# A change to a kernel

A Trainium2 kernel in Tile for eight cores. Each change is traced through the code before it is run; then its result is given, and at the end why.

## The inputs

From the reference program:

~~~python
D_MODEL = 1024
BATCH = 1
SEQ = 256
DEPTH = 1
GRID_W = 64
CTX_LEN = 256
EPS = 1e-6
GROUP_DIM = 64
CONV_GROUPS = 4
CONV_W = CONV_GROUPS * GROUP_DIM
CONV_K = 3
SGU_GROUPS = 4
SGU_W = SGU_GROUPS * GROUP_DIM
CHUNK = 128
NA_HEADS = 8
NA_HEAD_DIM = GROUP_DIM
NA_W = NA_HEADS * NA_HEAD_DIM
NA_KH = 8
NA_KW = 16
MIX_W = CONV_W + SGU_W + NA_W
IN_W = 3 * CONV_W + 2 * SGU_W + 3 * NA_W
PEER_HEADS = 8
PEER_NKEYS = 128
PEER_N = PEER_NKEYS * PEER_NKEYS
PEER_DKEY = 256
PEER_TOPK = 16
TOKEN_BLOCK = 128
kernel_name = "hybrid_conv_sgu_natten_peer_dit"
_drawn_inputs = setup_float32
def setup_float32(seed: int = 0) -> dict:
    key = jax.random.key(0)
    ks = jax.random.split(key, 21)
    D = D_MODEL
    def nrm(k, shape, s):
        return jax.random.normal(k, shape, jnp.float32) * s
    return {
        "x": nrm(ks[0], (BATCH, SEQ, D), 1.0),
        "c": nrm(ks[1], (BATCH, D), 1.0),
        "ctx": nrm(ks[2], (BATCH, CTX_LEN, D), 1.0),
        "c_ctx": nrm(ks[3], (D,), 1.0),
        "ada_w": nrm(ks[4], (DEPTH, D, 6 * D), 0.5 * D ** -0.5),
        "ada_b": nrm(ks[5], (DEPTH, 6 * D), 0.02),
        "norm1_g": 1.0 + nrm(ks[6], (DEPTH, D), 0.05),
        "w_in": nrm(ks[7], (DEPTH, D, IN_W), D ** -0.5),
        "conv_w": nrm(ks[8], (DEPTH, CONV_K, CONV_W), CONV_K ** -0.5),
        "sgu_w": nrm(ks[9], (DEPTH, SGU_GROUPS, CHUNK, CHUNK), CHUNK ** -0.5),
        "sgu_b": 1.0 + nrm(ks[10], (DEPTH, SGU_GROUPS, CHUNK), 0.1),
        "sgu_norm_g": 1.0 + nrm(ks[11], (DEPTH, SGU_W), 0.05),
        "na_rpb": nrm(ks[12], (DEPTH, NA_HEADS, 2 * NA_KH - 1, 2 * NA_KW - 1), 0.2),
        "out_norm_g": 1.0 + nrm(ks[13], (DEPTH, MIX_W), 0.05),
        "w_out": nrm(ks[14], (DEPTH, MIX_W, D), MIX_W ** -0.5),
        "norm2_g": 1.0 + nrm(ks[15], (DEPTH, D), 0.05),
        "peer_wq": nrm(ks[16], (DEPTH, D, PEER_HEADS * PEER_DKEY), D ** -0.5),
        "peer_subkeys": nrm(ks[17], (DEPTH, PEER_HEADS, 2, PEER_NKEYS, PEER_DKEY // 2), (PEER_DKEY // 2) ** -0.5),
        "peer_u": nrm(ks[18], (DEPTH, PEER_N, D), D ** -0.5),
        "peer_v": nrm(ks[19], (DEPTH, PEER_N, D), 0.5),
        "final_norm_g": 1.0 + nrm(ks[20], (D,), 0.05),
    }
def setup_float32(seed=0):
    import zlib
    import numpy as np
    out = dict(_drawn_inputs(seed))
    spreads = {}
    factors = {'sgu_b': 4.66, 'sgu_norm_g': 6.662, 'na_rpb': 4.662, 'out_norm_g': 2.932, 'norm2_g': 2.743}
    for name, (base, spread) in spreads.items():
        noise = np.random.default_rng([zlib.crc32(name.encode()), seed]).standard_normal(out[name].shape)
        drawn = base * np.exp(spread * noise) if base else spread * noise
        out[name] = __import__('jax').numpy.asarray(drawn.astype(out[name].dtype))
    for name, factor in factors.items():
        out[name] = (out[name] * factor).astype(out[name].dtype)
    return out
def setup_inputs():
    return {k: jnp.asarray(v).astype(jnp.bfloat16) for k, v in setup_float32(0).items()}
~~~

## The kernel

This version passes the check below. Parts that the changes do not touch are left out, as marked.

~~~python
import math
from contextlib import ExitStack
import ml_dtypes
import numpy as np
import concourse.bass as bass
from concourse import mybir
BF = mybir.dt.bfloat16
F32 = mybir.dt.float32
U16 = mybir.dt.uint16
A = mybir.AluOpType
AF = mybir.ActivationFunctionType
AX = mybir.AxisListType
ALL = ("core_a", "core_b", "hbm")
GRP = ("core_a", "core_b")
EPS = 1e-6
NEG = -1e30
def input_shard_spec():
    return {
        "peer_wq": (None, None, ALL),
        "peer_subkeys": (None, ALL, None, None, None),
        "peer_u": (None, ALL, None),
        "peer_v": (None, ALL, None),
# ... lines 23 to 31 left out
def _consts():
    p = np.arange(128)
    ident = np.eye(128)
    r2, cc = p // 64, p % 64
    exch = np.zeros((128, 128))
    exch[p, r2 * 64 + 63 - cc] = 1.0
    c = 63 - cc
    lo = np.clip(c - 8, 0, 48)
    kc = np.arange(64)
    mask = np.where((kc[None] >= lo[:, None]) & (kc[None] < lo[:, None] + 16), 0.0, -30000.0)
    sel = np.zeros((128, 2, 32))
    for t in range(2):
        sel[p, t, t * 16 + p % 16] = 1.0
    blk = (p[:, None] % 16 == p[None] % 16) * (1.0 / 1024)
    tab16 = np.zeros((2, 16, 16))
    tab16[0] = np.arange(16)[:, None] * 16
    tab16[1] = np.arange(16)[:, None]
    tab16 = np.broadcast_to(tab16.reshape(1, 512), (128, 512))
    iota = np.broadcast_to(p[None], (128, 128))
    first = np.concatenate([ident], 1)
    rest = np.concatenate([exch, mask, sel.reshape(128, 64), blk, tab16, iota], 1)
    return first.astype(ml_dtypes.bfloat16), rest.astype(ml_dtypes.bfloat16)
def kernel(tc, ins, outs):
    with ExitStack() as st:
        _body(tc, ins, outs, st)
def _body(tc, ins, outs, st):
    nc = tc.nc
    V, S, G, P = nc.vector, nc.scalar, nc.gpsimd, nc.tensor
    out = outs[0]
    sb = st.enter_context(tc.sbuf_pool(name="sb", bufs=1))
    ps = st.enter_context(tc.psum_pool(name="ps", bufs=1))
    cnt = [0]
    def tl(shape, dt=BF, name=None, tag=None):
        if tag:
            return sb.tile(shape, dt, name=name, tag=tag, bufs=1)
        return sb.tile(shape, dt, name=name)
    trn, acn = [0], [0]
    def trp(dt=BF, n=1024):
        cnt[0] += 1
        trn[0] += 1
        return ps.tile([128, n], dt, name=f"tr{cnt[0]}", tag=f"tr{trn[0] % 3}", bufs=1)
    def acc():
        cnt[0] += 1
        acn[0] += 1
        return ps.tile([128, 512], F32, name=f"ac{cnt[0]}", tag=f"acc{acn[0] % 4}", bufs=1)
    E = mybir.EngineType
    st.enter_context(tc.manual_schedule(engines={E.PE, E.Activation, E.DVE, E.Pool, E.SP}))
    c_first, c_rest = _consts()
    d_first = nc.inline_tensor(c_first, name="cfirst")
    d_rest = nc.inline_tensor(c_rest, name="crest")
    par_np = np.zeros((8, 2, 128))
    par_np[0::2, 0] = 1.0
    par_np[1::2, 1] = 1.0
    d_par = nc.inline_tensor(par_np.astype(ml_dtypes.bfloat16), name="cpar")
    d_oh = nc.inline_tensor(np.broadcast_to(np.eye(8)[:, None, :], (8, 128, 8)).astype(ml_dtypes.bfloat16), name="coh")
    LNEXP = "natural_log_exp_and_others"
    GELU = "gelu_apprx_tanh_and_others"
    hi = slice(64, 128)
    NCORES = [list(range(8))]
    e1s = tl([128, 32], F32, "e1s")
# ... lines 92 to 94 left out
    Y = tl([128, 256], name="Y")
# ... lines 96 to 100 left out
    x2r = tl([128, 8, 32], name="x2r")
    S.preload_act_table_set(LNEXP)
    ident = tl([128, 128], name="ident")
# ... lines 104 to 112 left out
    rpd = nc.dram_tensor("rpd", [15, 127], BF)
    V.memset(rowsB[:], 0.0)
    with nc.allow_non_contiguous_dma("256 single values, so the first chain needs no transpose"):
        nc.sync.dma_start(out=csT[:, 0:1], in_=ins["c"][0, :].unsqueeze(1))
        S.dma_start(out=csT[:, 1:2], in_=ins["c_ctx"][:].unsqueeze(1))
    nc.sync.dma_start(out=adaw[:, 0:2048], in_=ins["ada_w"][0, :, 0:2048])
    S.dma_start(out=ident[:], in_=d_first[:, :])
    S.dma_start(out=rpd[:, 48:79], in_=ins["na_rpb"][0, 0, :, :])
    for i in range(2):
        nc.sync.dma_start(out=xt[:, i, :], in_=ins["x"][0, i * 128:(i + 1) * 128, :])
    for i in range(2):
        nc.sync.dma_start(out=ct[:, i, :], in_=ins["ctx"][0, i * 128:(i + 1) * 128, :])
    G.dma_start(out=rowsA[0:48, :], in_=ins["ada_b"][0, :].rearrange("(b c) -> b c", c=128))
    G.dma_start(out=rowsA[48:56, :], in_=ins["norm1_g"][0, :].rearrange("(b c) -> b c", c=128))
    c1 = st.enter_context(ExitStack())
    cc = c1.enter_context(tc.collective(replica_groups=NCORES, shared_outs=[e1r[:], e1br[:], Yr[:], xar[:], sqr[:], x2r[:]], sems=8))
    sem = list(cc.sems)
    G.dma_start(out=rowsA[56:64, :], in_=ins["norm2_g"][0, :].rearrange("(b c) -> b c", c=128))
    G.dma_start(out=rowsB[1:4, 64:128], in_=ins["conv_w"][0, :, :])
    d_zero = nc.inline_tensor(np.zeros((15, 48), ml_dtypes.bfloat16), name="czero")
    for z in (0, 79):
        G.dma_start(out=rpd[:, z:z + 48], in_=d_zero[:, :])
    def gate(dma, after):
        tc.add_manual_dep(dma.ins, after.ins.name, mybir.DependencyInfo(mybir.DependencyClass.Sync, mybir.DependencyReason.DATA),
                          reason="keeps bulk loads behind an exchange")
    pid = nc.sync.partition_id()
    CA = 192
    crest = tl([128, c_rest.shape[1]], name="crest_sb")
    o = 0
    def cut(n):
        nonlocal o
        r = crest[:, o:o + n]
        o += n
        return r
    exch, mask, sel, blk, tab16, iotar = (cut(n) for n in (128, 64, 64, 128, 512, 128))
    wv = ins["w_in"][0, :, :].rearrange("(k p) c -> p k c", p=128)
    gid = pid // 2
    gpar = pid % 2
    cso = gid * 64 + gpar * 768
    epsc = tl([128, 1], F32, "epsc")
    V.memset(epsc[:], EPS)
    vk = tl([128, 4, 192], name="vk")
    scl = tl([128, 1], F32, "scl")
    bcol = tl([128, 1], F32, "bcol")
# ... lines 157 to 159 left out
    ones8 = tl([8, 128], name="ones8")
    V.memset(vk[:, :, 64:128], 1.0)
    V.memset(scl[0:64, :], 1.0)
    V.memset(scl[64:128, :], 1e-3)
    V.memset(bcol[0:64, :], 0.0)
    V.memset(bcol[64:128, :], EPS)
    V.memset(zp[:], 0.0)
    V.memset(ones[:], 1.0)
    V.memset(onec[:], 1.0)
    row1 = tl([128, 128], name="row1")
    bqs = tl([128, 256], name="bqs")
    V.memset(row1[:], 0.0)
    V.memset(row1[0:1, :], 1.0)
    V.memset(bqs[:], 0.0)
    onef = tl([128, 1], F32, "onef")
    V.memset(onef[:], 1.0)
    x2p = tl([128, 2, 8, 32], name="x2p")
    V.memset(x2p[:], 0.0)
    V.memset(ones8[:], 1.0)
    na1t = tl([128, 128], name="na1")
    ss1t = tl([128, 128], name="ss1")
    V.memset(na1t[:], 0.0)
    V.memset(na1t[:, 0:64], 1.0 / 64)
# ... lines 183 to 190 left out
    def warm(n):
        cnt[0] += 1
        fz = ps.tile([128, 128], F32, name=f"warm{cnt[0]}", tag="z", bufs=1)
        for _ in range(n):
            P.matmul(fz[:], lhsT=wz[:], rhs=wz[:], start=True, stop=True)
    ce = tl([128, 2], F32, "ce")
    S.activation(ce[:], csT[:], AF.Exp, scale=-1.0)
    V.tensor_scalar(ce[:], ce[:], 1.0, None, A.add)
    V.reciprocal(ce[:], ce[:])
    sT = tl([128, 2], name="sT")
    V.tensor_tensor(sT[:], csT[:], ce[:], A.mult)
    warm(12)
    pm = acc()
    for b_ in range(16):
        P.matmul(pm[:, 2 * b_:2 * b_ + 2], lhsT=adaw[:, b_ * 128:(b_ + 1) * 128], rhs=sT[:], start=True, stop=True)
    e1done = V.tensor_copy(e1s[:], pm[:, 0:32])
    inc = cc.remote_dma_broadcast_einops(e1r[:], e1s[:], remote_sem=sem[0], repeat="R p f -> S p R f")
    gate(nc.sync.dma_start(out=win[:, :, 0, :], in_=wv[:, :, bass.ds(pid * 64 + 1280, 64)]), e1done)
# ... lines 209 to 232 left out
    ut = tl([128, 16, 1024], name="ut")
    uv = ins["peer_u"][0, :, :].rearrange("(i j) d -> j i d", j=128)
    def uload(q, a, b_):
        return q.dma_start(out=ut[:, a:b_, :], in_=uv[:, a:b_, :])
# ... lines 237 to 239 left out
    G.dma_start(out=crest[:, 0:CA], in_=d_rest[:, 0:CA])
    cc.wait_inc(sem[0], inc, acquire=[e1r[:]])
    G.dma_start(out=sgw[:], in_=ins["sgu_w"][0, 0, :, :])
    G.dma_start(out=sgb[:], in_=ins["sgu_b"][0, 0:1, :])
    G.dma_start(out=sgg[:], in_=ins["sgu_norm_g"][0, :].partition_broadcast(128))
# ... lines 245 to 276 left out
    def xT(w, ka, pool):
        pt = pool()
        src = (xt, ct)[w]
        for kk in range(2):
            for i in range(2):
                P.matmul(pt[:, kk * 256 + i * 128:kk * 256 + (i + 1) * 128], lhsT=src[:, i, (ka + kk) * 128:(ka + kk + 1) * 128],
                         rhs=dgx[:, 2 * w + i, :], start=True, stop=True)
        return pt
    def xmod(pt, w, ka, eng):
        for kk in range(2):
            k = ka + kk
            src, dst = pt[:, kk * 256:(kk + 1) * 256], hT[:, k, w * 256:(w + 1) * 256]
            if eng == "v":
                r = V.tensor_scalar(dst, src, su[:, 8 + k, w:w + 1], su[:, k, w:w + 1], A.mult, A.add)
            else:
                r = S.activation(dst, src, AF.Identity, scale=su[:, 8 + k, w:w + 1], bias=su[:, k, w:w + 1])
        return r
    def proj(outp, cols_, k, w=0, first=0, last=7, **kw):
        P.matmul(outp, lhsT=cols_(k), rhs=hT[:, k, w * 256:(w + 1) * 256], start=(k == first), stop=(k == last), **kw)
# ... lines 296 to 298 left out
    prb = ps.tile([128, 8], BF, name="prb", tag="z", bufs=1)
# ... lines 300 to 304 left out
    def pq_(k, first=0, last=7):
        proj(pqk[:, 0:256], lambda k: win[:, k, 0:2, :], k, first=first, last=last)
# ... lines 307 to 335 left out
    prw = ps.tile([128, 128], BF, name="prw", tag="z", bufs=1)
# ... lines 337 to 343 left out
    def pg_():
        for k in range(8):
            proj(pg[:, 0:256], lambda k: win[:, k, 3:5, :], k)
    GC, GS = 0.044715, 2 * math.sqrt(2 / math.pi) * 0.044715
    def gelu_a(w, x):
        S.activation(w, x, AF.Square)
    def gelu_b(w, x):
        V.scalar_tensor_tensor(w, w, 1.0 / GC, x, A.add, A.mult)
# ... lines 352 to 354 left out
    def gelu_c(w):
        S.activation(w, w, AF.Exp, scale=-GS)
        S.activation(w, w, AF.Ln, bias=onef[:, 0:1])
        S.activation(w, w, AF.Exp, scale=-1.0)
# ... lines 359 to 383 left out
    def scores1(qt):
        pS = acc()
        pSs.append(pS)
        P.matmul(pS[:, 0:256], lhsT=qs[:, qt * 128:(qt + 1) * 128], rhs=ks[:, 0:256], start=True, stop=False)
        P.matmul(pS[:, 0:256], lhsT=exch, rhs=biasm[:, qt].rearrange("p a b -> p (a b)"), start=False, stop=True)
        P.matmul(pS[:, 256:512], lhsT=qs[:, qt * 128:(qt + 1) * 128], rhs=ks[:, 256:512], start=True, stop=True)
    def soft1(qt):
        V.tensor_reduce(nmx[:, qt:qt + 1], pSs[qt][:], AX.X, A.max, negate=True)
        S.activation(pr[:, qt, :], pSs[qt][:], AF.Exp, bias=nmx[:, qt:qt + 1])
# ... lines 393 to 401 left out
    skT = tl([128, 2, 128], name="skT")
# ... lines 403 to 405 left out
    def pT_(qt):
        pt = trp()
        for i in range(4):
            P.transpose(pt[:, i * 128:(i + 1) * 128], pr[:, qt, i * 128:(i + 1) * 128], ident[:])
        V.tensor_copy(pT[:, :, qt * 128:(qt + 1) * 128], pt[:, 0:512].rearrange("p (i t) -> p i t", i=4))
# ... lines 411 to 418 left out
    pT_(1)
    S.activation(svq[:], svq[:], AF.Ln, scale=1.0 / 64, bias=epsc[:, 0:1])
    S.activation(ug[hi, :], ug[hi, :], AF.Exp, scale=gsc[hi, 0:1], bias=gsc[hi, 1:2])
    S.activation(svq[:], svq[:], AF.Exp, scale=-0.5)
    S.activation(ug[hi, :], ug[hi, :], AF.Ln, bias=onef[hi, 0:1])
    S.activation(ug[hi, :], ug[hi, :], AF.Exp, scale=-1.0)
    V.tensor_tensor(zp[hi, 1:257], pv[hi, 0:256], s1c[hi, :], A.mult)
    pm2 = ps.tile([128, 32], F32, name="pm2", tag="z", bufs=1)
    for b_ in range(32):
        P.matmul(pm2[:, b_:b_ + 1], lhsT=adaw[:, (16 + b_) * 128:(17 + b_) * 128], rhs=sT[:, 0:1], start=True, stop=True)
    e1bdone = V.tensor_copy(e1bs[:], pm2[:, 0:32])
    incb = cc.remote_dma_broadcast_einops(e1br[:], e1bs[:], remote_sem=sem[1], repeat="R p f -> S p R f")
    for i in range(2):
        V.scalar_tensor_tensor(vk[:, i, 128:192], vg[:, i, :], svq[:, i:i + 1], sggp[:], A.mult, A.mult)
    pO = acc()
    for i in range(4):
        P.matmul(pO[:, 0:256], lhsT=vk[:, i, 0:128], rhs=pT[:, i, :], start=(i == 0), stop=(i == 3))
    pmx = ps.tile([128, 512], F32, name="pmx", tag="z", bufs=1)
    V.tensor_tensor(gt[hi, :], pg[hi, 0:256], ug[hi, :], A.mult)
    for j in range(3):
        P.matmul(pmx[:, 0:256], lhsT=dg[hi, j, :], rhs=zp[hi, j:j + 256], start=(j == 0), stop=False, skip_group_check=True)
    for i in range(2):
        P.matmul(pmx[:, i * 128:(i + 1) * 128], lhsT=vk[:, i, 64:192], rhs=sgwT[:], start=False, stop=False, skip_group_check=True)
        P.matmul(pmx[:, i * 128:(i + 1) * 128], lhsT=ones[:], rhs=sgbp[:], start=False, stop=True, skip_group_check=True)
    ysel = tl([128, 256], F32, "ysel", tag="b5")
    V.tensor_tensor(ysel[hi, :], pmx[hi, 0:256], gt[hi, :], A.mult)
    sqn = tl([128, 256], name="sqn")
    sqc = tl([128, 256], name="sqc")
    S.activation(sqn[:], pO[:, 0:256], AF.Square, scale=scl[:, 0:1])
    def utrans(i, ev=None):
        pu = trp()
        for k in range(8):
            P.transpose(pu[:, k * 128:(k + 1) * 128], ut[:, i, k * 128:(k + 1) * 128], ident[:])
        return ev(ut[:, i, :], pu[:]) if ev else pu
    psk = trp()
    for p in range(2):
        P.transpose(psk[:, 256 + p * 128:256 + (p + 1) * 128], xo[:, p, :], ident[:])
    for p in range(2):
        P.transpose(psk[:, p * 128:(p + 1) * 128], sk[:, p, :], ident[:])
    S.copy(skT[:].rearrange("p a b -> p (a b)"), psk[:, 0:256])
    S.activation(sqc[hi, :], ysel[hi, :], AF.Square)
    V.tensor_copy(ysel[0:64, :], pO[0:64, 0:256])
    V.tensor_copy(xoT[:].rearrange("p (t s q) -> p t q s", t=2, s=8), psk[:, 256:512].rearrange("p (t q s) -> p t q s", t=2, s=8))
    utrans(0, V.tensor_copy)
    pms = acc()
    P.matmul(pms[:, 0:256], lhsT=na1, rhs=sqn[:], start=True, stop=False)
    P.matmul(pms[:, 0:256], lhsT=ss1[hi, :], rhs=sqc[hi, :], start=False, stop=True)
    rs = tl([128, 256], F32, "rs", tag="b4")
    S.activation(rs[:], pms[:, 0:256], AF.Ln, bias=bcol[:, 0:1])
    S.activation(rs[:], rs[:], AF.Exp, scale=-0.5)
    g2r = tl([128, 1024], name="g2r", tag="pr")
    pgrs = []
    def g2rows():
        for h in range(2):
            pgr = acc()
            for k in range(4):
                P.matmul(pgr[:, k * 128:(k + 1) * 128], lhsT=g2b[:, 4 * h + k:4 * h + k + 1].to_broadcast([128, 128]), rhs=ident[:],
                         start=True, stop=True)
            pgrs.append(pgr)
    incy = []
    for t in range(2):
        tv = [z[:, t * 128:(t + 1) * 128].rearrange("p (q s) -> p q s", s=8) for z in (ysel, rs)]
        ydone = V.scalar_tensor_tensor(Y[:, t * 128:(t + 1) * 128].rearrange("p (s q) -> p q s", s=8), tv[0], cb[:, 0:1], tv[1], A.mult, A.mult)
        incy.append(cc.remote_dma_broadcast_einops(Yr[:, t], Y[:, t * 128:(t + 1) * 128], remote_sem=sem[2 + t], repeat="R p f -> S p R f"))
    gate(uload(nc.sync, 4, 5), e1bdone)
    nc.sync.dma_start(out=wq[:], in_=ins["peer_wq"][0, :, :].rearrange("(k p) c -> p k c", p=128))
    gate(uload(nc.sync, 5, 6), ydone)
    uload(nc.sync, 6, 7)
    cc.wait_inc(sem[1], incb, acquire=[e1br[:]])
    sv = tl([128, 32], F32, "sv")
    V.tensor_reduce(sv[:], e1br[:].rearrange("p r f -> p f r"), AX.X, A.add)
    V.tensor_tensor(sv[:, 0:16], sv[:, 0:16], cols[:, 16:32], A.add)
    V.tensor_tensor(sv[:, 16:24], sv[:, 16:24], b1p[:, 8:16], A.add)
    V.tensor_tensor(sv[:, 24:32], sv[:, 24:32], cols[:, 40:48], A.add)
    V.tensor_tensor(sv[:, 16:24], sv[:, 16:24], cols[:, 56:64], A.mult)
    g2b = tl([128, 8], name="g2b")
    h2T = tl([128, 8, 258], name="h2T")
    V.tensor_copy(h2T[:, :, 256:257], sv[:, 8:16].unsqueeze(2))
    V.tensor_copy(g2b[:], sv[:, 24:32])
    g1c = tl([128, 1], F32, "g1c")
    A2c = tl([128, 1], F32, "A2c")
    gA = tl([128, 1], F32, "gA")
    V.tensor_tensor_reduce(junk2[:, 0:8], sv[:, 0:8], oh8[:], 1.0, 0.0, A.mult, A.add, g1c[:, 0:1])
    V.tensor_tensor_reduce(junk2[:, 0:8], sv[:, 16:24], oh8[:], 1.0, 0.0, A.mult, A.add, A2c[:, 0:1])
    V.tensor_tensor(gA[:], g1c[:], A2c[:], A.mult)
    cc.wait_inc(sem[2], incy[0], acquire=[Yr[:, 0]])
    cc.wait_inc(sem[3], incy[1], acquire=[Yr[:, 1]])
    xoA = tl([128, 256], F32, "xoA", tag="ixx")
    V.tensor_scalar(xoA[:], xoT[:], A2c[:, 0:1], None, A.mult)
    utrans(1, S.copy)
    utrans(2, S.copy)
    utrans(3, S.copy)
    pu4 = utrans(4)
    x2 = tl([128, 256], F32, "x2")
    sq2 = tl([128, 256], name="sq2")
    psq = ps.tile([128, 256], F32, name="psq", tag="z", bufs=1)
    inca = []
    for t in range(2):
        tt = slice(t * 128, t * 128 + 128)
        po = acc()
        for k in range(8):
            P.matmul(po[:, 0:128], lhsT=wo[:, k, :], rhs=Yr[:, t, k, :], start=(k == 0), stop=(k == 7))
        V.scalar_tensor_tensor(x2[:, tt], po[:, 0:128], g1c[:, 0:1], xoT[:, tt], A.mult, A.add)
        S.activation(sq2[:, tt], x2[:, tt], AF.Square)
        V.scalar_tensor_tensor(xas[:, t], po[:, 0:128], gA[:, 0:1], xoA[:, tt], A.mult, A.add)
        if t == 1:
            g2rows()
        inca.append(cc.remote_dma_broadcast_einops(xar[:, t], xas[:, t], remote_sem=sem[4 + t], repeat="R p f -> S p R f"))
    pbq = trp(F32, 512)
    for p in range(2):
        for k in range(8):
            P.matmul(pbq[:, p:p + 1], lhsT=wq[:, k, p * 128:(p + 1) * 128], rhs=h2T[:, k, 256:257], start=(k == 0), stop=(k == 7))
    bq = tl([128, 2], name="bq")
    V.tensor_copy(bq[:], pbq[:, 0:2])
    V.tensor_copy(ut[:, 4, :], pu4[:])
    V.tensor_copy(g2r[:, 0:512], pgrs[0][:])
    P.matmul(psq[0:1, 0:256], lhsT=onec[:], rhs=sq2[:], start=True, stop=True)
    sqdone = S.copy(sqs[:], psq[0:1, 0:256])
    for p in range(2):
        P.matmul(pbq[0:1, 256 + p * 128:256 + (p + 1) * 128], lhsT=bq[:, p:p + 1], rhs=skT[:, p, :], start=True, stop=True)
    S.copy(bqs[0:1, :], pbq[0:1, 256:512])
    utrans(5, V.tensor_copy)
    utrans(6, V.tensor_copy)
    S.copy(g2r[:, 512:1024], pgrs[1][:])
    x2v = tl([128, 8, 2, 16], name="x2v")
    incq = cc.remote_dma_broadcast_einops(sqr[:], sqs[:], remote_sem=sem[6], repeat="R p f -> S (R p) f")
    G.tensor_copy(x2v[:], x2[:].rearrange("p (t s q) -> p s t q", t=2, s=8))
    incx = cc.remote_dma_broadcast_einops(x2r[:], x2v[:].rearrange("p s t q -> p (s t q)"), remote_sem=sem[7],
                                          rearrange="R p (S f) -> S p R f")
    gate(uload(nc.sync, 7, 8), sqdone)
    uload(nc.sync, 8, 10)
    nc.sync.dma_start(out=crest[:, CA:], in_=d_rest[:, CA:])
    uload(nc.sync, 10, 11)
    ul = tl([128, 5, 1024], name="ul", tag="xt")
    def ublock(i):
        us = ins["peer_u"][0, i * 128:(i + 1) * 128, :].rearrange("(e m) (k g d) -> g e (m k) d", m=4, k=8, g=4)
        return [nc.sync.dma_start(out=ul[32 * g:32 * g + 32, i - 11, :].rearrange("p (m k d) -> p (m k) d", m=4, k=8), in_=us[g]) for g in range(4)]
    for i in (11, 12, 13, 14):
        ublock(i)
    pqs = []
    cc.wait_inc(sem[6], incq, acquire=[sqr[:]])
    pb = trp(F32, 512)
    P.matmul(pb[:, 0:256], lhsT=ones8[:], rhs=sqr[:], start=True, stop=True)
    for t in range(2):
        cc.wait_inc(sem[4 + t], inca[t], acquire=[xar[:, t]])
        pqt = acc()
        pqs.append(pqt)
        for p in range(2):
            for k in range(8):
                P.matmul(pqt[:, p * 128:(p + 1) * 128], lhsT=wq[:, k, p * 128:(p + 1) * 128], rhs=xar[:, t, k, :], start=(k == 0), stop=(k == 7))
    rb = tl([128, 256], F32, "rb")
    S.activation(rb[:], pb[:, 0:256], AF.Ln, scale=1.0 / 1024, bias=epsc[:, 0:1])
    rbb = tl([128, 256], name="rbb")
    S.activation(rbb[:], rb[:], AF.Exp, scale=-0.5)
    qT = tl([128, 2, 256], name="qT")
    def rbt(t, n):
        return rbb[:, t * 128:(t + 1) * 128].unsqueeze(1).to_broadcast([128, n, 128])
    def h2mul(t, k, eng):
        eng.tensor_tensor(h2T[:, k:k + 4, t * 128:(t + 1) * 128], xar[:, t, k:k + 4, :], rbt(t, 4), A.mult)
    def qmul(t):
        dst = qT[:, :, t * 128:(t + 1) * 128]
        V.tensor_tensor(dst, pqs[t][:, 0:256].rearrange("p (a b) -> p a b", a=2), rbt(t, 2), A.mult)
    scs = []
    def scores(t):
        psc = trp(F32, 512) if t else ps.tile([128, 512], F32, name="psc0", tag="z", bufs=1)
        P.matmul(psc[:, 0:256], lhsT=row1[:], rhs=bqs[:], start=True, stop=False, skip_group_check=True)
        for p in range(2):
            P.matmul(psc[:, p * 128:(p + 1) * 128], lhsT=qT[:, p, t * 128:(t + 1) * 128], rhs=skT[:, p, :], start=False, stop=True, skip_group_check=True)
        if t == 0:
            scs.append(psc[:, 0:256].rearrange("p (a b) -> p a b", a=2))
        else:
            sc = tl([128, 2, 128], F32, f"sc{t}", tag="b3")
            S.copy(sc[:].rearrange("p a b -> p (a b)"), psc[:, 0:256])
            scs.append(sc)
    h2mul(1, 4, G)
    h2mul(0, 0, V)
    h2mul(1, 0, V)
    qmul(0)
    scores(0)
    h2mul(0, 4, V)
    S.preload_act_table_set(GELU)
    utrans(7, S.copy)
    cc.wait_inc(sem[7], incx, acquire=[x2r[:]])
    c1.close()
    e4r = [tl([16, 3, 8, 16], name=f"e4r{t}") for t in range(2)]
    Gsa = tl([128, 2, 8, 256], name="Gsa", tag="adaw")
    Gs = [Gsa[:, t] for t in range(2)]
    Gr = [tl([128, 8, 256], name=f"Gr{t}") for t in range(2)]
    e6r = [[tl([128, 512], name=f"e6r{t}{h}") for h in range(2)] for t in range(2)]
    finr = [tl([64, 8, 2, 128], name=f"finr{t}", tag=None if t else "xh2") for t in range(2)]
    c2 = st.enter_context(ExitStack())
    cc = c2.enter_context(tc.collective(replica_groups=NCORES, shared_outs=[z[:] for z in e4r + Gr + e6r[0] + e6r[1] + finr], sems=10))
    sem = list(cc.sems)
    for t in range(2):
        for e in range(2):
            G.tensor_copy(x2p[:, t].rearrange("p (a e) f -> p e a f", e=2)[:, e, :, 16 * e:16 * e + 16],
                          x2r[:].rearrange("p (a e) f -> p e a f", e=2)[:, e, :, 16 * t:16 * t + 16])
    iotaX = tl([128, 128, 16], name="iotaX", tag="ct")
    vt = tl([128, 16, 1024], name="vt")
    vv = ins["peer_v"][0, :, :].rearrange("(i j) d -> j i d", j=128)
    def vload(q, h, a, b_):
        return q.dma_start(out=vt[:, a:b_, h * 512:(h + 1) * 512], in_=vv[:, a:b_, h * 512:(h + 1) * 512])
    act = tl([128, 16, 256], name="act", tag="xhT")
    def acti(i):
        pa = acc()
        for n, k in enumerate(KO):
            P.matmul(pa[:, 0:257], lhsT=ut[:, i, k * 128:(k + 1) * 128], rhs=h2T[:, k, 0:257], start=(n == 0), stop=(n == 7))
        S.copy(ub[:, i:i + 1], pa[:, 256:257])
        S.activation(act[:, i, :], pa[:, 0:256], AF.Gelu_apprx_tanh, bias=ub[:, i:i + 1])
    def actb(b):
        acti(2 * b)
        acti(2 * b + 1)
    ub = tl([128, 16], F32, "ub")
    KO = (0, 1, 2, 3, 4, 5, 6, 7)
    def alloc_route(t):
        d = {}
        d["scx"] = tl([128, 2, 128], F32, f"scx{t}", tag=f"b{1 + t}")
# ... lines 636 to 646 left out
        d["zs"] = tl([128, 2], F32, f"zs{t}")
        return d
    def route_a(t, d):
        sc, scx, m = scs[t], d["scx"], d["m"]
        for p in range(2):
            V.max(m[:, p, 0:8], sc[:, p, :])
        for p in range(2):
            V.match_replace(scx[:, p, :], m[:, p, 0:8], sc[:, p, :], NEG)
        for p in range(2):
            V.max(m[:, p, 8:16], scx[:, p, :])
        G.tensor_tensor(d["cand"][:], m[:, 0, :].unsqueeze(2).to_broadcast([128, 16, 16]),
                        m[:, 1, :].unsqueeze(1).to_broadcast([128, 16, 16]), A.add)
        V.max_index(d["ix"][:, 0, 0:8], m[:, 0, 0:8], sc[:, 0, :])
    def route_b(t, d):
        sc, scx, m, ix, bm, candx = scs[t], d["scx"], d["m"], d["ix"], d["bm"], d["candx"]
        cf = d["cand"][:].rearrange("p a b -> p (a b)")
        V.max_index(ix[:, 0, 8:16], m[:, 0, 8:16], scx[:, 0, :])
        V.max(bm[:, 0:8], cf)
        G.tensor_scalar(d["zs"][:, 1:2], bm[:, 0:1], -0.5, None, A.mult)
        V.max_index(ix[:, 1, 0:8], m[:, 1, 0:8], sc[:, 1, :])
        V.match_replace(candx[:], bm[:, 0:8], cf, NEG)
        V.max_index(ix[:, 1, 8:16], m[:, 1, 8:16], scx[:, 1, :])
        if t:
            acti(11)
        S.copy(d["ixx"][:], ix[:, 0:2, :].unsqueeze(3).to_broadcast([128, 2, 16, 16]))
        V.max(bm[:, 8:16], candx[:])
        S.activation(d["eg"][:], bm[:], AF.Tanh, scale=0.5, bias=d["zs"][:, 1:2])
        if t:
            acti(12)
        V.max_index(d["pos"][:, 0:8], bm[:, 0:8], cf)
        V.max_index(d["pos"][:, 8:16], bm[:, 8:16], candx[:])
    def route_c(t, d):
        ix, ixx, eq, pk, eg, ed, zs = (d[n] for n in ("ix", "ixx", "eq", "pk", "eg", "ed", "zs"))
        V.tensor_scalar(ix[:, 2, :], d["pos"][:], 240, None, A.bitwise_and)
        V.tensor_scalar(ix[:, 3, :], d["pos"][:], 15, None, A.bitwise_and)
        V.tensor_scalar(ed[:], eg[:], -1.0, 1.0, A.mult, A.add)
        V.tensor_scalar(eg[:], eg[:], 1.0, None, A.add)
        V.reciprocal(ed[:], ed[:])
        V.tensor_tensor(eq[:], ix[:, 2:4, :].unsqueeze(2).to_broadcast([128, 2, 16, 16]),
                        tab16.rearrange("p (a b c) -> p a b c", a=2, b=16), A.is_equal)
        V.tensor_tensor_reduce(eg[:], eg[:], ed[:], 1.0, 0.0, A.mult, A.add, zs[:, 0:1])
        V.tensor_tensor(eq[:], eq[:], ixx[:], A.mult)
        V.reciprocal(zs[:, 0:1], zs[:, 0:1])
        G.tensor_scalar(pk[:, 32:48], eg[:], zs[:, 0:1], None, A.mult)
        with nc.allow_low_precision("small integers are exact in bf16"):
            return V.tensor_reduce(pk[:, 0:32].rearrange("p (a b) -> p a b", a=2), eq[:].rearrange("p a j k -> p a k j"), AX.X, A.add)
    rd = [alloc_route(t) for t in range(2)]
    incs4, incs5, ohs = [None, None], [None, None], [None, None]
    def send4(t):
        incs4[t] = cc.remote_dma_broadcast_einops(e4r[t][:], rd[t]["pk"][:].rearrange("p (a k) -> p a k", a=3), remote_sem=sem[t],
                                                  rearrange="R (S p) a k -> S p a R k")
    def recv4(t):
        cc.wait_inc(sem[t], incs4[t], acquire=[e4r[t][:]])
    GP = 64
    def onehot_a(t):
        p3 = trp()
        for a in range(3):
            P.transpose(p3[:, a * 16:(a + 1) * 16], e4r[t][:, a].rearrange("p r k -> p (r k)"), ident[0:16, 0:16])
        t3 = tl([128, 3, 16], name=f"t3{t}")
        V.tensor_copy(t3[:].rearrange("p a b -> p (a b)"), p3[:, 0:48])
        oh = tl([128, 2, 128, 16], name=f"oh{t}", tag=("xh", "hT")[t])
        ohj, ohi = oh[:, 0], oh[:, 1]
        V.tensor_tensor(ohi[:, 0:GP], iotaX[:, 0:GP], t3[:, 0, :].unsqueeze(1).to_broadcast([128, GP, 16]), A.is_equal)
        G.tensor_tensor(ohi[:, 0:GP], ohi[:, 0:GP], t3[:, 2, :].unsqueeze(1).to_broadcast([128, GP, 16]), A.mult)
        V.tensor_tensor(ohi[:, GP:128], iotaX[:, GP:128], t3[:, 0, :].unsqueeze(1).to_broadcast([128, 128 - GP, 16]), A.is_equal)
        ohs[t] = (ohj, ohi, t3)
    def onehot_b(t):
        ohj, ohi, t3 = ohs[t]
        V.tensor_tensor(ohj, iotaX[:], t3[:, 1, :].unsqueeze(1).to_broadcast([128, 128, 16]), A.is_equal)
        V.tensor_tensor(ohi[:, GP:128], ohi[:, GP:128], t3[:, 2, :].unsqueeze(1).to_broadcast([128, 128 - GP, 16]), A.mult)
    def gmat(t, engs):
        ohj, ohi, _ = ohs[t]
        for q in range(4):
            pg = acc()
            for j in range(4):
                P.matmul(pg[:, j * 128:(j + 1) * 128], lhsT=ohj[:, :, 4 * q + j], rhs=ohi[:, :, 4 * q + j], start=True, stop=True)
            dst = Gs[t].rearrange("p s (i t) -> p s i t", i=16)[:, :, :, 4 * q:4 * q + 4]
            engs[q](dst, pg[:].rearrange("p (t s i) -> p s i t", t=4, s=8))
    def send5(t):
        incs5[t] = cc.remote_dma_broadcast_einops(Gr[t][:], Gs[t].rearrange("p s f -> p (s f)"), remote_sem=sem[2 + t],
                                                  rearrange="R p (S f) -> S p R f")
    def recv5(t):
        cc.wait_inc(sem[2 + t], incs5[t], acquire=[Gr[t][:]])
    Wa = tl([128, 2, 16, 128], name="Wa", tag="win")
    def wmul(t, a, b_, eng=V):
        eng.tensor_tensor(Wa[:, t, a:b_].rearrange("p i (r t) -> p i r t", r=8), Gr[t][:].rearrange("p r (i t) -> p i r t", i=16)[:, a:b_],
                        act[:, a:b_, t * 128:(t + 1) * 128].rearrange("p i (r t) -> p i r t", r=8), A.mult)
    actb(0)
    route_a(0, rd[0])
    G.tensor_copy(iotaX[:], iotar.unsqueeze(2).to_broadcast([128, 128, 16]))
    qmul(1)
    pu8 = utrans(8)
    route_b(0, rd[0])
    S.copy(ut[:, 8, :], pu8[:])
    scores(1)
    actb(1)
    utrans(9, S.copy)
    acti(4)
    pk0 = route_c(0, rd[0])
    send4(0)
    gate(ublock(15)[0], pk0)
    vload(G, 0, 0, 8)
    utrans(10, S.copy)
    route_a(1, rd[1])
    recv4(0)
    onehot_a(0)
    acti(5)
    actb(3)
    vload(G, 0, 8, 16)
    onehot_b(0)
    for i in (11, 12, 13, 14, 15):
        V.transpose(ut[:, i, :].rearrange("p (k e m) -> p m k e", k=8, m=4), ul[:, i - 11, :].rearrange("p (m k e) -> p m k e", k=8, m=4))
    actb(4)
    gmat(0, (S.copy, S.copy, S.copy, S.copy))
    send5(0)
    vload(G, 1, 0, 4)
    acti(10)
    route_b(1, rd[1])
    recv5(0)
    wmul(0, 0, 4, G)
    wmul(0, 4, 8, G)
    route_c(1, rd[1])
    send4(1)
    vload(G, 1, 4, 10)
    vload(G, 1, 10, 16)
    acti(13)
    wmul(0, 8, 12)
    wmul(0, 12, 14)
    actb(7)
    fng = tl([128, 128], name="fng")
    for q in range(8):
        ch = q
        nc.sync.dma_start(out=fng[16 * q:16 * q + 16, :], in_=ins["final_norm_g"][128 * ch:128 * ch + 128].partition_broadcast(16))
    pzs = []
    def zinit(t):
        pz = trp(F32, 512)
        for b in range(8):
            q = b // 2
            P.matmul(pz[32 * q:32 * q + 32, 0:128], lhsT=x2p[:, t, b, :], rhs=ident[:], start=(b % 2 == 0), stop=False,
                     tile_position=(0, 32 * q), skip_group_check=True)
        pzs.append(pz)
    selv = sel.rearrange("p (t m) -> p t m", t=2)
    inc6, fos = {}, {}
    def mm2(t, h, c, n, last=False, hooks={}):
        if (t, h) not in fos:
            fos[t, h] = tl([128, 512], name=f"fo{t}{h}", tag=("fo", "eq")[h] if t == 0 else None)
        fo = fos[t, h]
        pf = acc()
        for i in range(16):
            if i in hooks:
                hooks[i]()
            P.matmul(pf[:, 0:n], lhsT=Wa[:, t, i, :], rhs=vt[:, i, h * 512 + c:h * 512 + c + n], start=(i == 0), stop=(i == 15))
        V.tensor_tensor(fo[:, c:c + n], pf[:, 0:n], g2r[:, h * 512 + c:h * 512 + c + n], A.mult)
        w = 8 if last else 4 + t
        inc6[w] = inc6.get(w, 0) + cc.remote_dma_broadcast_einops(e6r[t][h][:, c:c + n], fo[:, c:c + n], remote_sem=sem[w],
                                                                  rearrange="R (S p) f -> S (R p) f")
# ... lines 803 to 808 left out
    def collect(t):
        cc.wait_inc(sem[4 + t], inc6[4 + t], acquire=[e6r[t][0][:], e6r[t][1][:, 0:512 - 128 * t]])
        for b in range(8):
            if t and b == 7:
                cc.wait_inc(sem[8], inc6[8], acquire=[e6r[1][1][:, 384:512]])
            q, o_ = b // 2, b
            P.matmul(pzs[t][32 * q:32 * q + 32, 0:128], lhsT=selv[:, b % 2, :], rhs=e6r[t][o_ // 4][:, 128 * (o_ % 4):128 * (o_ % 4) + 128],
                     start=False, stop=(b % 2 == 1), tile_position=(0, 32 * q), skip_group_check=True)
    def norm_(t):
        pz, zc = pzs[t][:, 0:128], slice(t, t + 1)
        with nc.allow_low_precision("the sum over 128 columns is rounded once, for the product that adds up the column chunks"):
            S.activation(fins[t][:], pz, AF.Square, accum_out=zsb[:, zc])
        V.tensor_tensor(zf[t][:], pz, fng[:], A.mult)
    def norm_b(t):
        zc = slice(t, t + 1)
        pr2 = ps.tile([128, 1], F32, name=f"pr2{t}", tag="z", bufs=1)
        P.matmul(pr2[:], lhsT=blk, rhs=zsb[:, zc], start=True, stop=True)
        S.activation(zr[:, zc], pr2[:], AF.Ln, bias=epsc[:, 0:1])
        S.activation(zr[:, zc], zr[:, zc], AF.Exp, scale=-0.5)
        V.tensor_scalar(fins[t][:], zf[t][:], zr[:, zc], None, A.mult)
        for h in range(2):
            w = 9 if t and h else 6 + t
            for o in (2 * h, 2 * h + 1):
                inc7[w] = inc7.get(w, 0) + cc.remote_dma_broadcast_einops(finr[t][16 * o:16 * o + 16], fins[t][32 * o:32 * o + 32], remote_sem=sem[w],
                                                                          repeat="R (e p) f -> S p R e f", sizes={"e": 2})
    def store(t):
        for h in range(2):
            rows = slice(32 * h, 32 * h + 32) if t else slice(0, 64)
            if t or not h:
                w = 9 if t and h else 6 + t
                cc.wait_inc(sem[w], inc7[w], acquire=[finr[t][rows]])
                nc.sync.dma_start(out=ov[t][2 * h:2 * h + 2] if t else ov[t], in_=finr[t][rows].rearrange("p r e c -> p r (e c)"))
    def spread():
        recv4(1)
        wmul(0, 14, 16)
        onehot_a(1)
        onehot_b(1)
    mm2(0, 0, 0, 512, hooks={5: spread})
    zinit(0)
    zinit(1)
    gmat(1, (S.copy, V.tensor_copy, S.copy, V.tensor_copy))
    S.preload_act_table_set(LNEXP)
    send5(1)
    recv5(1)
    wmul(1, 0, 4)
    wmul(1, 4, 8)
    wmul(1, 8, 16)
    mm2(0, 1, 0, 512)
    def first_half():
        collect(0)
        norm_(0)
    mm2(1, 0, 0, 512, hooks={9: first_half, 13: lambda: norm_b(0)})
    store(0)
    mm2(1, 1, 0, 256)
    mm2(1, 1, 256, 128)
    mm2(1, 1, 384, 128, last=True)
    collect(1)
    norm_(1)
# ... lines 867 to 870 left out
~~~

## The check

Each version is built for the chip and then run in the instruction-level simulator with its race detector on. The run must end, and the outputs must be finite and agree with the reference within bounds. A version can fail by a data race, a semaphore race, a deadlock, NaN or inf, wrong values, a read of memory that it has not written, or a refusal by the build. The simulator fills memory that was never written with NaN and refuses most reads of bytes that still belong to an earlier tile. Tile gives a tile its slot at its first write; tiles of one tag take their slots in the order in which the code first writes them, while other ready work may be reordered; a deadlock over slots is found when the kernel is built.

## Change 1, to the kernel above

~~~diff
--- before.py
+++ after.py
@@ -43,13 +43,9 @@
     for t in range(2):
         sel[p, t, t * 16 + p % 16] = 1.0
     blk = (p[:, None] % 16 == p[None] % 16) * (1.0 / 1024)
-    tab16 = np.zeros((2, 16, 16))
-    tab16[0] = np.arange(16)[:, None] * 16
-    tab16[1] = np.arange(16)[:, None]
-    tab16 = np.broadcast_to(tab16.reshape(1, 512), (128, 512))
     iota = np.broadcast_to(p[None], (128, 128))
     first = np.concatenate([ident], 1)
-    rest = np.concatenate([exch, mask, sel.reshape(128, 64), blk, tab16, iota], 1)
+    rest = np.concatenate([exch, mask, sel.reshape(128, 64), blk, iota], 1)
     return first.astype(ml_dtypes.bfloat16), rest.astype(ml_dtypes.bfloat16)
 def kernel(tc, ins, outs):
     with ExitStack() as st:
@@ -66,6 +62,10 @@
             return sb.tile(shape, dt, name=name, tag=tag, bufs=1)
         return sb.tile(shape, dt, name=name)
     trn, acn = [0], [0]
+    def acct():
+        cnt[0] += 1
+        acn[0] += 1
+        return ps.tile([128, 1024], BF, name=f"at{cnt[0]}", tag=f"acc{acn[0] % 4}", bufs=1)
     def trp(dt=BF, n=1024):
         cnt[0] += 1
         trn[0] += 1
@@ -144,7 +144,11 @@
         r = crest[:, o:o + n]
         o += n
         return r
-    exch, mask, sel, blk, tab16, iotar = (cut(n) for n in (128, 64, 64, 128, 512, 128))
+    exch, mask, sel, blk, iotar = (cut(n) for n in (128, 64, 64, 128, 128))
+    tab16 = tl([128, 2, 16, 16], name="tab16")
+    for a in range(2):
+        for j in range(16):
+            G.memset(tab16[:, a, j, :], float(j * (16, 1)[a]))
     wv = ins["w_in"][0, :, :].rearrange("(k p) c -> p k c", p=128)
     gid = pid // 2
     gpar = pid % 2
@@ -166,11 +170,6 @@
     V.memset(zp[:], 0.0)
     V.memset(ones[:], 1.0)
     V.memset(onec[:], 1.0)
-    row1 = tl([128, 128], name="row1")
-    bqs = tl([128, 256], name="bqs")
-    V.memset(row1[:], 0.0)
-    V.memset(row1[0:1, :], 1.0)
-    V.memset(bqs[:], 0.0)
     onef = tl([128, 1], F32, "onef")
     V.memset(onef[:], 1.0)
     x2p = tl([128, 2, 8, 32], name="x2p")
@@ -445,8 +444,8 @@
     sqn = tl([128, 256], name="sqn")
     sqc = tl([128, 256], name="sqc")
     S.activation(sqn[:], pO[:, 0:256], AF.Square, scale=scl[:, 0:1])
-    def utrans(i, ev=None):
-        pu = trp()
+    def utrans(i, ev=None, pu=None):
+        pu = trp() if pu is None else pu
         for k in range(8):
             P.transpose(pu[:, k * 128:(k + 1) * 128], ut[:, i, k * 128:(k + 1) * 128], ident[:])
         return ev(ut[:, i, :], pu[:]) if ev else pu
@@ -467,14 +466,14 @@
     S.activation(rs[:], pms[:, 0:256], AF.Ln, bias=bcol[:, 0:1])
     S.activation(rs[:], rs[:], AF.Exp, scale=-0.5)
     g2r = tl([128, 1024], name="g2r", tag="pr")
-    pgrs = []
+    g2t = tl([8, 128], name="g2t")
+    g2d = nc.dram_tensor("g2d", [8, 128], BF)
+    g2dma = []
     def g2rows():
-        for h in range(2):
-            pgr = acc()
-            for k in range(4):
-                P.matmul(pgr[:, k * 128:(k + 1) * 128], lhsT=g2b[:, 4 * h + k:4 * h + k + 1].to_broadcast([128, 128]), rhs=ident[:],
-                         start=True, stop=True)
-            pgrs.append(pgr)
+        pgt = trp()
+        P.transpose(pgt[0:8, 0:128], g2b[:], ident[:])
+        S.copy(g2t[:], pgt[0:8, 0:128])
+        g2dma.append(nc.sync.dma_start(out=g2d[:, :], in_=g2t[:]))
     incy = []
     for t in range(2):
         tv = [z[:, t * 128:(t + 1) * 128].rearrange("p (q s) -> p q s", s=8) for z in (ysel, rs)]
@@ -528,18 +527,13 @@
     for p in range(2):
         for k in range(8):
             P.matmul(pbq[:, p:p + 1], lhsT=wq[:, k, p * 128:(p + 1) * 128], rhs=h2T[:, k, 256:257], start=(k == 0), stop=(k == 7))
-    bq = tl([128, 2], name="bq")
+    bq = tl([128, 2], F32, "bq")
     V.tensor_copy(bq[:], pbq[:, 0:2])
     V.tensor_copy(ut[:, 4, :], pu4[:])
-    V.tensor_copy(g2r[:, 0:512], pgrs[0][:])
     P.matmul(psq[0:1, 0:256], lhsT=onec[:], rhs=sq2[:], start=True, stop=True)
     sqdone = S.copy(sqs[:], psq[0:1, 0:256])
-    for p in range(2):
-        P.matmul(pbq[0:1, 256 + p * 128:256 + (p + 1) * 128], lhsT=bq[:, p:p + 1], rhs=skT[:, p, :], start=True, stop=True)
-    S.copy(bqs[0:1, :], pbq[0:1, 256:512])
-    utrans(5, V.tensor_copy)
-    utrans(6, V.tensor_copy)
-    S.copy(g2r[:, 512:1024], pgrs[1][:])
+    utrans(5, V.tensor_copy, acct())
+    utrans(6, V.tensor_copy, acct())
     x2v = tl([128, 8, 2, 16], name="x2v")
     incq = cc.remote_dma_broadcast_einops(sqr[:], sqs[:], remote_sem=sem[6], repeat="R p f -> S (R p) f")
     G.tensor_copy(x2v[:], x2[:].rearrange("p (t s q) -> p s t q", t=2, s=8))
@@ -550,10 +544,18 @@
     nc.sync.dma_start(out=crest[:, CA:], in_=d_rest[:, CA:])
     uload(nc.sync, 10, 11)
     ul = tl([128, 5, 1024], name="ul", tag="xt")
-    def ublock(i):
-        us = ins["peer_u"][0, i * 128:(i + 1) * 128, :].rearrange("(e m) (k g d) -> g e (m k) d", m=4, k=8, g=4)
-        return [nc.sync.dma_start(out=ul[32 * g:32 * g + 32, i - 11, :].rearrange("p (m k d) -> p (m k) d", m=4, k=8), in_=us[g]) for g in range(4)]
-    for i in (11, 12, 13, 14):
+    def ublock(i, m0=0):
+        w = (4 - m0) * 256
+        us = ins["peer_u"][0, i * 128:(i + 1) * 128, :].rearrange("(e m) (k g d) -> g e m k d", m=4, k=8, g=4)[:, :, m0:4].rearrange("g e m k d -> g e (m k) d")
+        return [nc.sync.dma_start(out=ul[32 * g:32 * g + 32, i - 11, 0:w].rearrange("p (n d) -> p n d", d=32), in_=us[g]) for g in range(4)]
+    def vtrans(i, m0=0):
+        w = (4 - m0) * 256
+        V.transpose(ut[:, i, :].rearrange("p (k e m) -> p m k e", k=8, m=4)[:, m0:4], ul[:, i - 11, 0:w].rearrange("p (m k e) -> p m k e", k=8, m=4 - m0))
+    ublock(11, 2)
+    for h in range(2):
+        nc.sync.dma_start(out=ul[64 * h:64 * h + 64, 0, 512:1024],
+                          in_=ins["peer_u"][0, 11 * 128:12 * 128, h * 512:(h + 1) * 512].rearrange("(e m) d -> e m d", m=4)[:, 0:2, :])
+    for i in (12, 13, 14):
         ublock(i)
     pqs = []
     cc.wait_inc(sem[6], incq, acquire=[sqr[:]])
@@ -578,12 +580,17 @@
     def qmul(t):
         dst = qT[:, :, t * 128:(t + 1) * 128]
         V.tensor_tensor(dst, pqs[t][:, 0:256].rearrange("p (a b) -> p a b", a=2), rbt(t, 2), A.mult)
+        if t == 0:
+            for p in range(2):
+                V.tensor_scalar(dst[:, p], dst[:, p], bq[:, p:p + 1], None, A.add)
+    def qadd():
+        for p in range(2):
+            S.activation(qT[:, p, 128:256], qT[:, p, 128:256], AF.Identity, bias=bq[:, p:p + 1])
     scs = []
     def scores(t):
         psc = trp(F32, 512) if t else ps.tile([128, 512], F32, name="psc0", tag="z", bufs=1)
-        P.matmul(psc[:, 0:256], lhsT=row1[:], rhs=bqs[:], start=True, stop=False, skip_group_check=True)
         for p in range(2):
-            P.matmul(psc[:, p * 128:(p + 1) * 128], lhsT=qT[:, p, t * 128:(t + 1) * 128], rhs=skT[:, p, :], start=False, stop=True, skip_group_check=True)
+            P.matmul(psc[:, p * 128:(p + 1) * 128], lhsT=qT[:, p, t * 128:(t + 1) * 128], rhs=skT[:, p, :], start=True, stop=True)
         if t == 0:
             scs.append(psc[:, 0:256].rearrange("p (a b) -> p a b", a=2))
         else:
@@ -591,11 +598,11 @@
             S.copy(sc[:].rearrange("p a b -> p (a b)"), psc[:, 0:256])
             scs.append(sc)
     h2mul(1, 4, G)
+    h2mul(0, 4, G)
     h2mul(0, 0, V)
-    h2mul(1, 0, V)
     qmul(0)
     scores(0)
-    h2mul(0, 4, V)
+    h2mul(1, 0, V)
     S.preload_act_table_set(GELU)
     utrans(7, S.copy)
     cc.wait_inc(sem[7], incx, acquire=[x2r[:]])
@@ -609,20 +616,20 @@
     c2 = st.enter_context(ExitStack())
     cc = c2.enter_context(tc.collective(replica_groups=NCORES, shared_outs=[z[:] for z in e4r + Gr + e6r[0] + e6r[1] + finr], sems=10))
     sem = list(cc.sems)
-    for t in range(2):
-        for e in range(2):
-            G.tensor_copy(x2p[:, t].rearrange("p (a e) f -> p e a f", e=2)[:, e, :, 16 * e:16 * e + 16],
-                          x2r[:].rearrange("p (a e) f -> p e a f", e=2)[:, e, :, 16 * t:16 * t + 16])
     iotaX = tl([128, 128, 16], name="iotaX", tag="ct")
     vt = tl([128, 16, 1024], name="vt")
     vv = ins["peer_v"][0, :, :].rearrange("(i j) d -> j i d", j=128)
     def vload(q, h, a, b_):
         return q.dma_start(out=vt[:, a:b_, h * 512:(h + 1) * 512], in_=vv[:, a:b_, h * 512:(h + 1) * 512])
     act = tl([128, 16, 256], name="act", tag="xhT")
-    def acti(i):
+    def acti(i, half=None, mid=None):
         pa = acc()
         for n, k in enumerate(KO):
+            if n == 4 and half:
+                half()
             P.matmul(pa[:, 0:257], lhsT=ut[:, i, k * 128:(k + 1) * 128], rhs=h2T[:, k, 0:257], start=(n == 0), stop=(n == 7))
+        if mid:
+            mid()
         S.copy(ub[:, i:i + 1], pa[:, 256:257])
         S.activation(act[:, i, :], pa[:, 0:256], AF.Gelu_apprx_tanh, bias=ub[:, i:i + 1])
     def actb(b):
@@ -683,7 +690,7 @@
         V.tensor_scalar(eg[:], eg[:], 1.0, None, A.add)
         V.reciprocal(ed[:], ed[:])
         V.tensor_tensor(eq[:], ix[:, 2:4, :].unsqueeze(2).to_broadcast([128, 2, 16, 16]),
-                        tab16.rearrange("p (a b c) -> p a b c", a=2, b=16), A.is_equal)
+                        tab16[:], A.is_equal)
         V.tensor_tensor_reduce(eg[:], eg[:], ed[:], 1.0, 0.0, A.mult, A.add, zs[:, 0:1])
         V.tensor_tensor(eq[:], eq[:], ixx[:], A.mult)
         V.reciprocal(zs[:, 0:1], zs[:, 0:1])
@@ -737,25 +744,35 @@
     qmul(1)
     pu8 = utrans(8)
     route_b(0, rd[0])
+    qadd()
     S.copy(ut[:, 8, :], pu8[:])
-    scores(1)
-    actb(1)
+    acti(2)
+    acti(3, mid=lambda: scores(1))
     utrans(9, S.copy)
     acti(4)
     pk0 = route_c(0, rd[0])
     send4(0)
+    for t in range(2):
+        for e in range(2):
+            G.tensor_copy(x2p[:, t].rearrange("p (a e) f -> p e a f", e=2)[:, e, :, 16 * e:16 * e + 16],
+                          x2r[:].rearrange("p (a e) f -> p e a f", e=2)[:, e, :, 16 * t:16 * t + 16])
     gate(ublock(15)[0], pk0)
     vload(G, 0, 0, 8)
     utrans(10, S.copy)
     route_a(1, rd[1])
     recv4(0)
-    onehot_a(0)
-    acti(5)
+    acti(5, half=lambda: onehot_a(0))
     actb(3)
     vload(G, 0, 8, 16)
     onehot_b(0)
-    for i in (11, 12, 13, 14, 15):
-        V.transpose(ut[:, i, :].rearrange("p (k e m) -> p m k e", k=8, m=4), ul[:, i - 11, :].rearrange("p (m k e) -> p m k e", k=8, m=4))
+    vtrans(11, 2)
+    for i in (12, 13, 14, 15):
+        vtrans(i)
+    pu11 = trp()
+    for k in range(8):
+        hs = slice(64 * (k // 4), 64 * (k // 4) + 64)
+        P.transpose(pu11[:, k * 64:(k + 1) * 64], ul[hs, 0, 512 + (k % 4) * 128:640 + (k % 4) * 128], ident[hs, hs])
+    S.copy(ut[:, 11, :].rearrange("p (k e m) -> p k e m", k=8, m=4)[:, :, :, 0:2], pu11[:, 0:512].rearrange("p (k e m) -> p k e m", k=8, m=2))
     actb(4)
     gmat(0, (S.copy, S.copy, S.copy, S.copy))
     send5(0)
@@ -764,19 +781,21 @@
     route_b(1, rd[1])
     recv5(0)
     wmul(0, 0, 4, G)
-    wmul(0, 4, 8, G)
-    route_c(1, rd[1])
+    pk1 = route_c(1, rd[1])
     send4(1)
     vload(G, 1, 4, 10)
     vload(G, 1, 10, 16)
     acti(13)
+    wmul(0, 4, 8)
     wmul(0, 8, 12)
     wmul(0, 12, 14)
     actb(7)
+    gate(nc.sync.dma_start(out=g2r[:], in_=g2d[:, :].flatten().partition_broadcast(128)), g2dma[0])
     fng = tl([128, 128], name="fng")
     for q in range(8):
-        ch = q
-        nc.sync.dma_start(out=fng[16 * q:16 * q + 16, :], in_=ins["final_norm_g"][128 * ch:128 * ch + 128].partition_broadcast(16))
+        dma = nc.sync.dma_start(out=fng[16 * q:16 * q + 16, :], in_=ins["final_norm_g"][128 * q:128 * q + 128].partition_broadcast(16))
+        if q == 0:
+            gate(dma, pk1)
     pzs = []
     def zinit(t):
         pz = trp(F32, 512)
@@ -843,7 +862,7 @@
         wmul(0, 14, 16)
         onehot_a(1)
         onehot_b(1)
-    mm2(0, 0, 0, 512, hooks={5: spread})
+    mm2(0, 0, 0, 512, hooks={4: spread})
     zinit(0)
     zinit(1)
     gmat(1, (S.copy, V.tensor_copy, S.copy, V.tensor_copy))
~~~

### Trace

1. Hunks in order.
 - `_consts`: `tab16` leaves `c_rest`, which becomes 512 columns wide.
 - New `acct`: a bf16 [128,1024] PSUM tile on the `acc` tags.
 - `cut` list shortened; `tab16` becomes an SBUF tile filled by 32 `G.memset`s.
 - `row1` and `bqs` removed.
 - `utrans` takes an optional `pu`.
 - `g2rows`: one transpose, `g2t`, DRAM `g2d`; `pgrs` gone.
 - `bq` F32; bias matmuls gone; `utrans(5)` and `utrans(6)` use `acct()`.
 - `ublock`/`vtrans` take `m0`; block 11 is split between two load forms.
 - `qmul(0)` adds `bq`; `qadd` is new; `scores` loses the row1 matmul.
 - `h2mul` reordered, one moved to G; `x2p` copies move after `send4(0)`.
 - `acti` gets `half`/`mid`; `scores(1)` and `onehot_a(0)` go inside.
 - Block 11: `vtrans(11, 2)` plus `pu11`, eight transposes and an S copy.
 - `wmul(0,4,8)` moves to V; `g2r` loaded by gated DMA; `fng` gated on `pk1`; hook 5 becomes 4.

2. Constants. The cuts 128+64+64+128+128 = 512 equal the new width. `CA` = 192 still covers `exch` and `mask`; `sel`, `blk` and `iotar` arrive with `crest[:, CA:]`. The memsets give `tab16[:,0,j,:]` = 16j and `[:,1,j,:]` = j, as before, and 240 is exact in bf16. `crest` loses 1024 bytes per partition and `tab16` takes 1024; `row1` and `bqs` free 768 while `g2t` takes 256. Space does not grow.

3. Does the query bias survive? Before, `bq`·`skT` was added to every token's row. Now `qT[d,tok]` gains `bq[d,p]`, so the product with `skT[:,p,:]` gives the same sum. For t=0, `qmul` adds it on V before `scores(0)`. For t=1, `qadd` stands after `qmul(1)` and before `scores(1)`. The bias is [128,1] F32 in SBUF, legal for both engines. Identity is filler in every table set per the Trainium skill. In `psc`, p=0 finishes before p=1's `start=True` clears bits, and clearing leaves data. Equal.

4. `g2r`. The transpose of `g2b` [128,8] gives [8,128], row k holding chunk k. Flattened and broadcast, column k*128+c is `g2b[c,k]`, the value the old matmul produced. The DRAM read needs an order after the DRAM write: `gate(..., g2dma[0])` is a Sync dependency on that DMA. `g2r` is first written there, ahead of `mm2(0,0)`, its first reader. On SP the store waits for `S.copy(g2t)`, which needs only `g2b` and the PE, so no cycle.

5. PSUM tag rotation. From psk as slot 0: u0=1, u1=2, u2=0, u3=1, pu4=2, pgt=0, pbq=1, pb=2, u7=0, pu8=1, psc1=2, u9=0, u10=1, p3=2, pu11=0, p3'=1, z0=2, z1=0. `pb` reuses pu4's slot; `V.tensor_copy(ut[:, 4, :], pu4[:])` stands earlier and depends on nothing later. `pu8` is read by `S.copy` before u10. The two `pz` tiles take slots whose last readers come earlier. On `acc`, two `pgr` go and two `acct` come, so later tiles keep their tags, and 1024 bf16 is 2048 bytes, one bank. No slot deadlock.

6. Nested PE work. `onehot_a(0)` now runs between k=3 and k=4 of `acti(5)`. Its transposes write a `tr` bank, and a transpose clears bits only in its own bank, so `pa`'s sum continues. It waits for `e4r[0]`, sent by `send4(0)` earlier on every core. `scores(1)` in `acti(3)` uses another bank too. Hook 4 still precedes i=14, the first use of `wmul(0,14,16)`. Sound.

7. Moved elementwise work. `h2mul(0,4,G)` reads `xar` and `rbb`, SBUF only. The `x2p` copies read `x2r` after `sem[7]` was awaited and before `zinit`. `wmul(0,4,8)` on V follows `recv5(0)` and acts 4 to 7. `gate(dma, pk1)` holds SP for a V result that needs only SP loads issued earlier. These hold.

8. Block 11, indices. `ublock(11, 2)` puts m=2,3 in `ul[...,0:512]`: 2*8*32 = 512. `vtrans(11, 2)` writes columns k*128+4e+m for m=2,3. The two extra loads put row 4e+m (m=0,1), half h, at partition 64h+2e+m, columns 512 to 1023; [32,2,512] and [64,512] hold the same element count in the same order. For k=0, `hs` is 0:64 and columns 512:640; for k=3, columns 896:1024; for k=4, `hs` is 64:128 and 512:640 again, which is dimension 512. `pu11[d, k*64+2e+m]` then lands at k, e, m in 0:2. All 1024 columns of `ut[:,11]` are written, before `acti(11)` in `route_b(1)`. Values correct.

9. Block 11, PE placement. `P.transpose(pu11[:, k * 64:(k + 1) * 64], ul[hs, 0, ...], ident[hs, hs])` contracts 64 partitions. k=0..3 start at partition 0, k=4..7 at partition 64, so they occupy two disjoint row tiles. All eight outputs fit columns 0:512 bf16 = 1024 bytes of a single tile: one bank, all four quadrants. Can k=3 and k=4 be in the array together? The Trainium skill's tensor-engine page says matmuls in different row groups run concurrently, starting about 4 ns apart, and its PSUM page says different row tiles may not access one bank at the same time, that software must synchronise them, and that doing so raises the collision error.

10. Does anything order k=3 before k=4? Both are on the PE queue, and nothing waits between them: k=4's input comes from another load, issued long before, and no other engine's instruction stands between. Tile keeps two TensorE instructions in one bank by queue order only, which does not suffice across row tiles. `pmx` and `pms` do mix `hi` operands with full ones, and `pmx` also with the K=1 `ones` at partition 0, but those pairs are not of one tiling mode. `collect` and `zinit` use column tiles, which are allowed one bank. Nothing printed in the old kernel puts disjoint row tiles of one tiling mode into one bank; `pu11` is the first.

11. Weighing. Arithmetic, tags, gates and memory lifetimes come out right. The one place left open is the k=3 to k=4 step in `pu11`: two unordered TensorE writes from row tiles 0 and 64 into the same bank. It is met on every schedule in which both inputs are already loaded, which is the expected one. What remains uncertain is whether the detector models row-tile concurrency. The forecast is a PSUM bank conflict reported as a data race.

Verdict before the run: it fails with a data race (chance of passing: 40 in 100).

### Result

The version failed with a data race.

~~~text
concourse.bass_interp.WorkerRaceCondition: Worker process crashed during simulation: 1 (exit code 1), 2 (exit code 1), 3 (exit code 1), 4 (exit code 1), 5 (exit code 1), 6 (exit code 1), 7 (exit code 1), 8 (exit code 1)
Worker 1 raised bass_rust.PsumBankConflict: PSUM bank conflict (core 0): PE WRITE(tr54_1105) and the earlier PE WRITE(tr54_1105) both use PSUM bank 4, partitions 0-31, and nothing orders them: the earlier instruction is PE instruction #890 and engine PE is only synchronized with PE instructions through #796. PSUM collision: two Tensor Engine matmuls from different row tiles (stationary operands at SBUF partitions 0 and 64, tiling mode 64x128) write the same PSUM bank quadrant (partitions 0-127 and 0-127) without ordering. The PE array runs different row tiles of one tiling mode concurrently; o [cut]
Prior Instruction I-1109 :  PE Matmult out=[dt.bfloat16@tr54_1105_set+192:[[1024, 128], [1, 64]]] in=[dt.bfloat16@ident_114_set:[[128, 64], [1, 64]], dt.bfloat16@ul_782_set+896:[[5120, 64], [1, 128]]] start_tensor_calc=True stop_tensor_calc=True is_transpose=True tile_size=(64, 128) tile_position=(0, 0) ldweights=False  layer=timed_kernel
Current Instruction I-1110 :  PE Matmult out=[dt.bfloat16@tr54_1105_set+256:[[1024, 128], [1, 64]]] in=[dt.bfloat16@ident_114_set+8256:[[128, 64], [1, 64]], dt.bfloat16@ul_782_set+328192:[[5120, 64], [1, 128]]] start_tensor_calc=True stop_tensor_calc=True is_transpose=True tile_size=(64, 128) tile_position=(64, 0) ldweights=False  layer=timed_kernel
Prior Instruction Traceback:
File "kernel.py", line 52, in kernel
_body(tc, ins, outs, st)
File "kernel.py", line 774, in _body
P.transpose(pu11[:, k * 64:(k + 1) * 64], ul[hs, 0, 512 + (k % 4) * 128:640 + (k % 4) * 128], ident[hs, hs])
~~~

## Trying a fix

Steps 9 and 10 found this fault: I-1109 (k=3, row tile 0) and I-1110 (k=4, row tile 64) both write `tr54_1105`, bank 4. A repair can put each row tile in its own bank; a second `trp()` does, keeping block 11's transposes. No other printed place slips likewise.

~~~diff
--- before.py
+++ after.py
@@ -769,9 +769,11 @@
     for i in (12, 13, 14, 15):
         vtrans(i)
-    pu11 = trp()
-    for k in range(8):
-        hs = slice(64 * (k // 4), 64 * (k // 4) + 64)
-        P.transpose(pu11[:, k * 64:(k + 1) * 64], ul[hs, 0, 512 + (k % 4) * 128:640 + (k % 4) * 128], ident[hs, hs])
-    S.copy(ut[:, 11, :].rearrange("p (k e m) -> p k e m", k=8, m=4)[:, :, :, 0:2], pu11[:, 0:512].rearrange("p (k e m) -> p k e m", k=8, m=2))
+    for h in range(2):
+        pu11 = trp()
+        hs = slice(64 * h, 64 * h + 64)
+        for k in range(4):
+            P.transpose(pu11[:, k * 64:(k + 1) * 64], ul[hs, 0, 512 + k * 128:640 + k * 128], ident[hs, hs])
+        S.copy(ut[:, 11, :].rearrange("p (k e m) -> p k e m", k=8, m=4)[:, 4 * h:4 * h + 4, :, 0:2],
+               pu11[:, 0:256].rearrange("p (k e m) -> p k e m", k=4, m=2))
     actb(4)
     gmat(0, (S.copy, S.copy, S.copy, S.copy))
~~~

The two live tiles lie in different banks, and each receives four transposes from one row tile. Rotation by step 5's count becomes pu11 in slots 0 and 1, p3' in 2, z0 in 0, z1 in 1; every earlier reader of those slots stands before, so no slot cycle arises. Each copy reads only its 256 written columns. What remains is a later fault that the race hid, such as the bf16 rounding of the biased `qT`; a pass is likely. Chance of passing: 84 in 100.

The patched version passed the check.

The run confirms that one `pu11` tile per half passes with the rest of the change in place, though the patched version was not run on a chip; no other hunk was tested alone. The patch cures the fault. It keeps all eight transposes and costs one more `tr` tile, in a second bank, and one more `S.copy`; the later `tr` slots shift by one. An `acct()` tile for one half would also separate the banks, but that was not run, and it would shift the later `acc` tags.

## Why change 1 failed

The rule is in the Trainium skill's PSUM page: different row tiles may not write one bank × quadrant at once, and software must order them; PE queue order is not enough. Before the change block 11 went through `V.transpose` alone, so no PE write was involved.

A chip is exposed to the same fault: the PSUM page records that two TensorE writes from different row tiles of one tiling mode into one bank × quadrant raise the collision error at four or more fp32 columns per matmul, and give silently wrong sums at 1-2 columns. That a pair of transposes behaves the same way is inferred, since neither version was run on a chip.

The trace in hindsight. Steps 9 and 10 decided it, and what they say of `pu11` holds. The slot rotation in step 5, the `acc` count, and the index arithmetic of step 8 recount as written. Step 10's claim about the old kernel is limited to what is printed. The result settles step 11's doubt whether the detector models row-tile concurrency: it does. The patched version keeps every other hunk of the change, so in the simulator those raised no failure there; its extra `trp()` shifts the later tags by one, and that also built.

To carry over. When a change adds matmuls or transposes whose operands start at different SBUF partitions with fewer than 128 rows, check that outputs from disjoint row tiles of one tiling mode do not share a PSUM bank and quadrant without a wait or an explicit drain between them; PE queue order does not provide one.
